# A change to a kernel

A Trainium2 kernel in raw Bass. Each change is traced through the code before it is run; then its result is given, and at the end why.

## The inputs

From the reference program:

~~~python
D_MODEL = 1024
BATCH = 1
SEQ = 1024
DEPTH = 2
ROPE_THETA = 10000.0
NORM_EPS = 1e-6
Q_BLOCK = 128
DIFF_HEADS = 4
DIFF_HEAD_DIM = 64
DIFF_QK_WIDTH = DIFF_HEADS * 2 * DIFF_HEAD_DIM
DIFF_WIDTH = DIFF_HEADS * 2 * DIFF_HEAD_DIM
DIFF_SUBLN_EPS = 1e-5
MLA_HEADS = 4
MLA_NOPE_DIM = 64
MLA_ROPE_DIM = 32
MLA_V_DIM = 64
MLA_Q_RANK = 256
MLA_KV_RANK = 128
MLA_WIDTH = MLA_HEADS * MLA_V_DIM
RET_HEADS = 4
RET_QK_DIM = 64
RET_V_DIM = 64
RET_CHUNK = 128
RET_QK_WIDTH = RET_HEADS * RET_QK_DIM
RET_WIDTH = RET_HEADS * RET_V_DIM
RET_GN_EPS = 1e-6
MIX_WIDTH = DIFF_WIDTH + MLA_WIDTH + RET_WIDTH
IN_SIZES = (DIFF_QK_WIDTH, DIFF_QK_WIDTH, DIFF_WIDTH,
            MLA_Q_RANK, MLA_KV_RANK, MLA_ROPE_DIM,
            RET_QK_WIDTH, RET_QK_WIDTH, RET_WIDTH, RET_WIDTH)
IN_COLS = sum(IN_SIZES)
FFN_HIDDEN = -(-8 * D_MODEL // (3 * 256)) * 256
kernel_name = "hybrid_diff_mla_retention_block"
_drawn_inputs = setup_inputs
def setup_inputs(seed: int = 0) -> dict:
    key = jax.random.key(seed)
    ks = jax.random.split(key, 24)
    f32 = jnp.float32
    L = DEPTH
    def dense(k, shape, fan_in):
        return jax.random.normal(k, shape, f32) * (fan_in ** -0.5)
    def gain(k, shape):
        return 1.0 + 0.01 * jax.random.normal(k, shape, f32)
    x = jax.random.normal(ks[0], (BATCH, SEQ, D_MODEL), f32)
    positions = (jnp.arange(SEQ, dtype=jnp.int32)[None, :]
                 + jax.random.randint(ks[1], (BATCH, 1), 0, 1024, dtype=jnp.int32))
    return {
        "x": x,
        "positions": positions,
        "attn_norm": gain(ks[2], (L, D_MODEL)),
        "w_in": dense(ks[3], (L, D_MODEL, IN_COLS), D_MODEL),
        "diff_lam_q1": 0.1 * jax.random.normal(ks[4], (L, DIFF_HEAD_DIM), f32),
        "diff_lam_k1": 0.1 * jax.random.normal(ks[5], (L, DIFF_HEAD_DIM), f32),
        "diff_lam_q2": 0.1 * jax.random.normal(ks[6], (L, DIFF_HEAD_DIM), f32),
        "diff_lam_k2": 0.1 * jax.random.normal(ks[7], (L, DIFF_HEAD_DIM), f32),
        "diff_subln": gain(ks[8], (L, 2 * DIFF_HEAD_DIM)),
        "mla_q_norm": gain(ks[9], (L, MLA_Q_RANK)),
        "mla_w_uq": dense(ks[10], (L, MLA_Q_RANK, MLA_HEADS * (MLA_NOPE_DIM + MLA_ROPE_DIM)), MLA_Q_RANK),
        "mla_kv_norm": gain(ks[11], (L, MLA_KV_RANK)),
        "mla_w_ukv": dense(ks[12], (L, MLA_KV_RANK, MLA_HEADS * (MLA_NOPE_DIM + MLA_V_DIM)), MLA_KV_RANK),
        "ret_gn_w": gain(ks[13], (L, RET_WIDTH)),
        "ret_gn_b": 0.01 * jax.random.normal(ks[14], (L, RET_WIDTH), f32),
        "w_out": dense(ks[15], (L, MIX_WIDTH, D_MODEL), MIX_WIDTH),
        "ffn_norm": gain(ks[16], (L, D_MODEL)),
        "w_gate": dense(ks[17], (L, D_MODEL, FFN_HIDDEN), D_MODEL),
        "w_up": dense(ks[18], (L, D_MODEL, FFN_HIDDEN), D_MODEL),
        "w_down": dense(ks[19], (L, FFN_HIDDEN, D_MODEL), FFN_HIDDEN),
        "final_norm": gain(ks[20], (D_MODEL,)),
    }
def setup_inputs(seed=0):
    import zlib
    import numpy as np
    out = dict(_drawn_inputs(seed))
    spreads = {}
    factors = {'attn_norm': 3.706,
     'diff_subln': 7.842,
     'mla_q_norm': 8.0,
     'mla_kv_norm': 8.0,
     'ret_gn_w': 8.0,
     'ret_gn_b': 8.0,
     'ffn_norm': 6.233,
     'final_norm': 5.914}
    for name, (base, spread) in spreads.items():
        noise = np.random.default_rng([zlib.crc32(name.encode()), seed]).standard_normal(out[name].shape)
        drawn = base * np.exp(spread * noise) if base else spread * noise
        out[name] = jnp.asarray(drawn.astype(out[name].dtype))
    for name, factor in factors.items():
        out[name] = (out[name] * factor).astype(out[name].dtype)
    return out
~~~

## The kernel

This version passes the check below. Parts that the changes do not touch are left out, as marked.

~~~python
import math
from contextlib import ExitStack
import numpy as np
import concourse.bass as bass
from concourse import mybir
F32 = mybir.dt.float32
F32R = mybir.dt.float32r
I32 = mybir.dt.int32
ALU = mybir.AluOpType
ACT = mybir.ActivationFunctionType
AX_X = mybir.AxisListType.X
P = 128
DEPTH = 2
SEQ = 1024
D = 1024
T = SEQ // P
KD = D // P
DESC = range(T - 1, -1, -1)
DIFF_HEADS, DIFF_DIM = 4, 64
MLA_HEADS, NOPE, ROPE, MLA_V = 4, 64, 32, 64
# ... lines 21 to 23 left out
RET_PAIRS = RET_HEADS // 2
# ... lines 25 to 41 left out
Z_MLA, Z_RET, Z_UNITS = 4 * T, 5 * T, 7 * T
ROPE_RET = 4 * T
# ... lines 44 to 46 left out
PT_RINGS = sum(groups_of_four(t) for t in range(T))
RING = 2 * KD + 4 * (T + PT_RINGS) + (T + 4 * (T + PT_RINGS)) + 2 * T + 2 * 2 * KD
PARTS = 4
# ... lines 50 to 53 left out
def diff_rings():
    ring, after = 2 * KD, {}
# ... lines 56 to 62 left out
PER = dict(
# ... lines 64 to 74 left out
    r_vlo=2 * T, r_take=2 * T, r_xz=2 * T, r_kzhi=2 * T, r_kzlo=2 * T, ri_done=2 * T, r_at=2 * T, r_athi=2 * T, r_atlo=2 * T,
# ... lines 76 to 107 left out
def hybrid_block_kernel(nc, x, positions, attn_norm, w_in, diff_lam_q1, diff_lam_k1, diff_lam_q2, diff_lam_k2,
# ... lines 109 to 116 left out
    KB = 1024
    HT, WSLOT, XREG, EREG, MREG, CREG = 0, 64 * KB, 128 * KB, 160 * KB, 176 * KB, 200 * KB
    def sb(name, shape, dt, at):
        return nc.alloc_sbuf_tensor_at(name, shape, dt, offset=base + at)
# ... lines 121 to 126 left out
    slots = [WSLOT, WSLOT + 32 * KB]
# ... lines 128 to 150 left out
    mpt_hi = [pt_hi, sb("mpt_hi1", [P, T, P], F32R, slots[1])]
    mpt_lo = [pt_lo, sb("mpt_lo1", [P, T, P], F32R, slots[1] + 4 * KB)]
    rope_a = [sb(f"rope_a{i}", [P, 4, 2, 32], F32, MREG + (8 + i) * KB) for i in range(2)]
    rope_b = [sb(f"rope_b{i}", [P, 4, 2, 32], F32, MREG + (10 + i) * KB) for i in range(2)]
    qk_rot = [sb(f"qk_rot{i}", [P, 4, 2, 64], F32, MREG + (12 + 2 * i) * KB) for i in range(2)]
    d_mx = [sb(f"d_mx{i}", [P, P], F32, MREG + 16 * KB + 512 * i) for i in range(2)]
    d_sum = [sb(f"d_sum{i}", [P, P], F32, MREG + 22 * KB + 512 * i) for i in range(2)]
    m_sum = [sb(f"m_sum{i}", [P, MLA_V], F32, slots[1] + 8 * KB + 256 * i) for i in range(2)]
    square_out = sb("square_out", [P, P], F32, MREG + 17 * KB)
    m_q = sb("m_q", [P, T, MLA_HEADS, MLA_QK], F32, MREG)
    m_k = sb("m_k", [P, T, MLA_HEADS, MLA_QK], F32, MREG + 12 * KB)
    m_z = [sb(f"m_z{u}", [P, MLA_COLS], F32, slots[1] + 16 * KB + 4 * MLA_COLS * u) for u in range(T)]
# ... lines 163 to 171 left out
    gn_w = sb("gn_w", [P, RET_W], F32, EREG + 2 * KB)
    gn_b = sb("gn_b", [P, RET_W], F32, EREG + 3 * KB)
    rt_hi = [sb(f"rt_hi{i}", [P, 3, P], F32R, HT + 12 * KB + 1536 * i) for i in range(3)]
    rt_lo = [sb(f"rt_lo{i}", [P, 3, P], F32R, HT + 17 * KB + 1536 * i) for i in range(3)]
    rk_hi = [sb(f"rk_hi{i}", [P, P], F32R, EREG + 10 * KB + 512 * i) for i in range(2)]
# ... lines 177 to 186 stand in the diff
    r_at_lo = [sb(f"r_at_lo{i}", [P, 2 * P], F32R, HT + (10 + i) * KB) for i in range(2)]
    r_st = sb("r_st", [P, P], F32, MREG + 13 * KB)
    r_sum = [sb(f"r_sum{i}", [P, 2, RET_DIM], F32, MREG + 13 * KB + 512 + 512 * i) for i in range(2)]
    r_st2 = [sb(f"r_st2{i}", [P, 2, P], F32R, HT + (27 + i) * KB) for i in range(3)]
    r_gate = [sb(f"r_gate{i}", [P, P], F32, MREG + 17 * KB + 512 * i) for i in range(6)]
    r_norm = [sb(f"r_norm{i}", [P, P], F32, MREG + 20 * KB + 512 * i) for i in range(2)]
    r_mx = [sb(f"r_mx{i}", [P, P], F32, MREG + 21 * KB + 512 * i) for i in range(2)]
    rows, rows1 = sb("rows", [P, 4, D], F32, MREG), sb("rows1", [P, 4, D], F32, EREG)
    row_square = sb("row_square", [P, D], F32, MREG + 16 * KB)
    act_hi = sb("act_hi", [P, GM, SEQ], F32R, EREG)
    act_lo = sb("act_lo", [P, GM, SEQ], F32R, EREG + 8 * KB)
    f_gate = [sb(f"f_gate{i}", [P, 512], F32, MREG + 2 * i * KB) for i in range(2)]
    f_prod = [sb(f"f_prod{i}", [P, 512], F32, MREG + (4 + 2 * i) * KB) for i in range(2)]
    final_gain = sb("final_gain", [P, D], F32, MREG + 20 * KB)
# ... lines 201 to 210 left out
    ident = keep("ident", [P, P])
# ... lines 212 to 228 left out
    xz = small(2, 4)
# ... lines 230 to 263 left out
    with ctx:
        ctx.enter_context(nc.allow_non_contiguous_dma(reason="columns of gains and positions, a few KB"))
        banks = ctx.enter_context(nc.psum_tensor("banks", [P, 8, 512], F32))
        S = {name: ctx.enter_context(nc.semaphore(name)) for name in PER}
# ... lines 268 to 276 left out
        RET_INNER, RET_STATE, RET_OUT = (0, 1), 7, (2, 3)
        def tokens(t, n=1):
            return slice(t * P, (t + n) * P)
# ... lines 280 to 283 left out
        MLA_UNITS = MLA_HEADS * T
        MLA_STEPS = range(MLA_UNITS + 3)
        RET_UNITS = RET_PAIRS * T
        ret_unit_at = {(7 if n < T else 13) + n: n for n in range(RET_UNITS)}
# ... lines 288 to 293 left out
        def _(sp):
            sp.dma_start(consts[:], const_dram).then_inc(S["const_in"], 16)
            sp.dma_start(ident[:], const_dram[:, C_IDENT:C_IDENT + P]).then_inc(S["const_in"], 16)
            sp.dma_start(xz[:], const_dram[:, C_XZ:C_XZ + 8]).then_inc(S["const_in"], 16)
            sp.dma_start(cd[:], const_dram[:, C_CD:C_CD + 2]).then_inc(S["const_in"], 16)
            sp.dma_start(pos_int[:], positions.rearrange("b (t p) -> p (b t)", p=P)).then_inc(S["pos_in"], 16)
            for half in range(2):
                tiles = slice(4 * half, 4 * half + 4)
                sp.dma_start(X[:, tiles, :], x[0].rearrange("(t p) d -> p t d", p=P)[:, tiles, :]).then_inc(S[f"x_in{half}"], 16)
            const2 = const_dram[:, C_LAM:C_LAM + 2 * DEPTH].rearrange("p (l c) -> l p c", l=DEPTH)
            mixed = mixed_dram.rearrange("(t p) d -> t p d", p=P)
            with sp.Fori(0, DEPTH) as L:
                def arrives(dst, src, name):
                    sp.dma_start(dst, src).then_inc(S[name], 16)
# ... lines 308 to 325 left out
                sp.wait_ge(S["gu_done"], L * PER["gu_done"] + GU_CREDIT)
                load_diff(0)
                sp.wait_ge(S["fd_done"], L * PER["fd_done"] + D_CREDIT)
                load_diff(1)
                sp.wait_ge(S["x_in0"], 16)
                sp.wait_ge(S["x_in1"], 16)
                sp.wait_ge(S["d_add"], L * PER["d_add"] + ADD_CREDIT)
                arrives(x_dram.rearrange("(t p) d -> p t d", p=P), X[:], "x_saved")
                def next_chunk(h):
                    sp.wait_ge(S["z_done"], L * PER["z_done"] + T * (h + 1))
# ... lines 336 to 345 left out
                def store_mixed(ready, n, t, col, width, tile, unit):
                    sp.wait_ge(S[ready], L * PER[ready] + n)
# ... lines 348 to 355 left out
                sp.wait_ge(S["z_done"], L * PER["z_done"] + Z_MLA + T)
                load_ret(0)
                for h in range(MLA_HEADS):
                    for t in DESC:
                        a = DIFF_HEADS * T + h * T + (T - 1 - t)
                        store_mixed("o_out", a + 1, t, MIX_MLA + h * MLA_V, MLA_V, m_mx[a % 2][:], a)
                        if h * T + T - 1 - t == 9:
                            sp.wait_ge(S["z_done"], L * PER["z_done"] + Z_RET + T)
                            load_ret(1)
                        if h * T + T - 1 - t == 25:
                            sp.wait_ge(S["z_done"], L * PER["z_done"] + Z_UNITS)
                            load_out(0)
                sp.wait_ge(S["pv_done"], L * PER["pv_done"] + ATT_UNITS)
                arrives(decay[:], decay_dram.rearrange("p (a n) -> p a n", a=RET_PAIRS), "ret_in")
                arrives(gn_w[:], ret_gn_w[L].partition_broadcast(P), "ret_in")
                arrives(gn_b[:], ret_gn_b[L].partition_broadcast(P), "ret_in")
# ... lines 372 to 382 stand in the diff
                            f"x_back{half}")
                wgv = w_gate[L].rearrange("(k p) n -> p k n", p=P)
                wuv = w_up[L].rearrange("(k p) n -> p k n", p=P)
                wdv = w_down[L].rearrange("(g k p) n -> g p k n", p=P, k=GM)
                def load_gu(g, m):
                    arrives(w_gu[m][2][:, 0], wgv[:, :, bass.ds(g * GROUP + m * P, P)], f"fg_in{m}")
                    arrives(w_gu[m][2][:, 1], wuv[:, :, bass.ds(g * GROUP + m * P, P)], f"fg_in{m}")
                sp.wait_ge(S["out_done"], L * PER["out_done"] + T)
                load_gu(0, 0)
                load_gu(0, 1)
                sp.wait_ge(S["out_done"], L * PER["out_done"] + 2 * T)
                arrives(w_dn[2][:], wdv[0], "fd_in")
                with sp.Fori(1, GROUPS) as g:
                    for m in range(GM):
                        sp.wait_ge(S["gu_done"], L * PER["gu_done"] + g * 4 + (2 * (m + 1) - 4 + GU_CREDIT))
                        load_gu(g, m)
                    sp.wait_ge(S["fd_done"], L * PER["fd_done"] + g * 2 * T + D_CREDIT)
                    arrives(w_dn[2][:], wdv[g], "fd_in")
            sp.wait_ge(S["gu_done"], DEPTH * PER["gu_done"] + GU_CREDIT)
            sp.dma_start(final_gain[:], final_norm.partition_broadcast(P)).then_inc(S["final_in"], 16)
            for t in range(T):
                if t < FINAL_POOL:
                    sp.wait_ge(S["y_pool"], t + 1)
                else:
                    sp.wait_ge(S["y_dve"], t + 1 - FINAL_POOL)
                sp.dma_start(out[0].rearrange("(t p) d -> t p d", p=P)[t], X[:, t, :]).then_inc(S[f"y_out{t % 4}"], 16)
            for i in range(4):
                sp.wait_ge(S[f"y_out{i}"], 16 * T // 4)
        @block.tensor
        def _(pe):
            pe.wait_ge(S["const_in"], 64)
            pe.wait_ge(S["ident_ok"], 2)
            pe.sem_inc(S["gu_done"], GU_CREDIT)
            pe.sem_inc(S["fd_done"], D_CREDIT)
# ... lines 417 to 423 left out
            with pe.Fori(0, DEPTH) as L:
                ring, freed = [0], [0]
                def ring_empty():
                    if ring[0] > freed[0]:
                        pe.wait_ge(S["tr_free"], L * PER["tr_free"] + ring[0])
# ... lines 429 to 435 left out
                def transpose_rows(tiles, ready, count, blocks=range(KD)):
                    pe.wait_ge(S[ready], L * PER[ready] + count)
                    for k in blocks:
# ... lines 439 to 441 left out
                        tr.then_inc(S["tr_done"], 1)
                def project(u, t, chunk, w, n, parts=(0, 1)):
                    if 0 in parts:
                        pe.wait_ge(S["w_hi"], L * PER["w_hi"] + PARTS * (chunk + 1))
                        pe.wait_ge(S["w_lo"], L * PER["w_lo"] + chunk + 1)
                        if u > T:
                            pe.wait_ge(S["z_free"], L * PER["z_free"] + u)
                        elif u >= 2:
                            pe.wait_ge(S["z_free"], L * PER["z_free"] + u - 1)
# ... lines 451 to 465 left out
                def diff_transpose(u):
                    pe.wait_ge(S["rope_sum"], L * PER["rope_sum"] + u + 1)
# ... lines 468 to 470 left out
                    tr.then_inc(S["tr_done"], 1)
# ... lines 472 to 493 left out
                def transpose_probs(tile, t):
                    for b in range(0, t + 1, 4):
# ... lines 496 to 498 left out
                        tr.then_inc(S["tr_done"], 1)
# ... lines 500 to 516 left out
                for a in DIFF_STEPS:
# ... lines 518 to 527 left out
                    if a >= T:
                        pe.wait_ge(S["z_free"], L * PER["z_free"] + min(DIFF_UNITS, a + T - 1))
# ... lines 530 to 532 left out
                def mla_transpose_latents(u):
# ... lines 534 to 537 left out
                    tr.then_inc(S["tr_done"], 1)
# ... lines 539 to 555 left out
                def mla_transpose(u):
# ... lines 557 to 563 left out
                    pe.transpose(bank[0:MLA_QK, P:2 * P], m_k[:, t, h, :], ident[:]).then_inc(S["tr_done"], 1)
# ... lines 565 to 602 left out
                def ret_project(a, part):
                    if a in ret_unit_at:
                        n = ret_unit_at[a]
                        project(Z_RET + n, n % T, CH_RET + n // T, w_ret, 4 * P, (part,))
                for a in MLA_STEPS:
                    if a < MLA_UNITS and a % T:
# ... lines 609 to 612 left out
                    mla_output(a - 2)
                    if a < MLA_UNITS and a % T == 0:
                        mla_scores(a)
                    if a + T < MLA_UNITS:
                        mla_transpose(a + T)
                def ret_transpose(p, t):
# ... lines 619 to 626 stand in the diff
                ret_ready = {}
                def ret_inner(p, t):
                    n = p * T + t
                    pe.wait_ge(S["tr_free"], L * PER["tr_free"] + ret_ready[n])
                    if n >= 1:
                        pe.wait_ge(S["r_at"], L * PER["r_at"] + n)
# ... lines 633 to 637 left out
                    if t < T - 1:
# ... lines 639 to 641 left out
                        pe.wait_ge(S["r_vlo"], L * PER["r_vlo"] + n + 1)
# ... lines 643 to 646 left out
                def ret_output(p, t):
# ... lines 648 to 650 left out
                    pe.wait_ge(S["r_vlo"], L * PER["r_vlo"] + n + 1)
# ... lines 652 to 674 left out
                pe.wait_ge(S["z_free"], L * PER["z_free"] + Z_UNITS)
# ... lines 676 to 695 left out
                pe.wait_ge(S["tr_free"], L * PER["tr_free"] + RING)
                pe.wait_ge(S["out_add"], L * PER["out_add"] + 2 * T)
                pe.sem_inc(S["passed"], 1)
# ... lines 699 to 727 left out
        def _(act):
# ... lines 729 to 735 left out
            with act.Fori(0, DEPTH) as L:
                ring = [0]
                def round_ring():
                    ring[0] += 1
                    act.wait_ge(S["tr_done"], L * PER["tr_done"] + ring[0])
                    return ring[0] - 1
                def round_weights(chunk, n_in, parts, whole=PARTS):
                    act.wait_ge(S[f"w_in{slot(chunk)}"], L * PER[f"w_in{slot(chunk)}"] + n_in)
                    for hi, raw in parts:
                        act.activation(hi, raw, ACT.Copy).then_inc(S["w_hi"], PARTS // whole)
# ... lines 746 to 751 left out
                def high_rows(half, gain, blocks=range(KD)):
                    for k in blocks:
                        r = round_ring()
                        act.activation(ht_hi[:, k, tokens(4 * half, 4)], banks[:, NORM_BANKS[r % 4], :], ACT.Copy,
                                       scale=gain[:, k:k + 1] if gain is not None else 1.0).then_inc(S["tr_hi"], 1)
                def weights(chunk, parts=range(PARTS)):
# ... lines 758 to 768 left out
                    step = KD // PARTS
# ... lines 770 to 781 left out
                def diff_v(u):
                    if Z_MLA <= u < Z_MLA + T:
                        act.wait_ge(S["z_done"], L * PER["z_done"] + u + 1)
                        act.activation(m_z[u - Z_MLA][:], banks[:, z_bank(u), 0:MLA_COLS], ACT.Copy).then_inc(S["z_free"], 1)
                    if 0 <= u < DIFF_UNITS:
# ... lines 787 to 789 left out
                        act.activation(dv[u % V_SLOTS][:, 0, :], banks[:, z_bank(u), 2 * P:3 * P], ACT.Copy).then_inc(S["v_hi"], 1)
                def diff_qk(u):
# ... lines 792 to 795 left out
                    act.activation(dk[:, :, tokens(t)], bank[:, 1], ACT.Copy).then_inc(S["tr_hi"], 1)
# ... lines 797 to 800 left out
                def high_probs(a, t, hi=pt_hi, behind=0):
                    for b in range(0, t + 1, 4):
# ... lines 803 to 806 left out
                        act.activation(hi[:, b:b + n, :], banks[:, TR_BANKS[r % 2], 0:n * P].rearrange("p (b n) -> p b n", n=P),
                                       ACT.Copy).then_inc(S["tr_hi"], 1)
# ... lines 809 to 841 left out
                def mla_squares(u):
                    z = m_z[u][:]
                    if u == 0:
                        act.wait_ge(S["z_free"], L * PER["z_free"] + Z_MLA + T)
# ... lines 846 to 852 left out
                def mla_high(u):
# ... lines 854 to 856 left out
                    act.activation(ct_hi[u % 2][:].rearrange("p b n -> p (b n)"), banks[:, TR_BANKS[r % 2], 0:3 * P], ACT.Copy).then_inc(S["tr_hi"], 1)
                def mla_up(u):
# ... lines 859 to 865 left out
                    act.activation(m_v[:, t, :, 0, :], kvb[:, :, NOPE:], ACT.Copy).then_inc(S["m_vhi"], 1)
                    act.activation(m_q[:, t, :, 0:NOPE], qb[:, :, 0:NOPE], ACT.Copy)
                    act.activation(m_k[:, t, :, 0:NOPE], kvb[:, :, 0:NOPE], ACT.Copy).then_inc(S["m_nope"], 1)
                def mla_qk(u):
# ... lines 870 to 872 left out
                    act.activation(mq_hi[:, tokens(t)], bank[:, 0:P], ACT.Copy, scale=MLA_SCALE)
                    act.activation(mk_hi[:, tokens(t)], bank[:, P:2 * P], ACT.Copy).then_inc(S["tr_hi"], 1)
# ... lines 875 to 883 left out
                def ret_gate_and_v(n):
# ... lines 885 to 888 left out
                    if n == 0:
                        act.wait_ge(S["z_free"], L * PER["z_free"] + Z_UNITS)
                    act.activation(rv[n % 5][:, :, 0, :], r_z[n][:, 2 * P:3 * P].rearrange("p (j d) -> p j d", j=2), ACT.Copy).then_inc(S["v_hi"], 1)
                    act.activation(r_gate[n % 6][:], r_z[n][:, 3 * P:4 * P], ACT.Silu)
                def ret_scaled(n):
                    act.wait_ge(S["rope_sum"], L * PER["rope_sum"] + ROPE_RET + n + 1)
                    if n >= 3:
# ... lines 896 to 902 stand in the diff
                    act.wait_ge(S["r_xz"], L * PER["r_xz"] + n + 1)
                    if n >= 2:
                        act.wait_ge(S["ri_done"], L * PER["ri_done"] + n - 1)
                        if rs_count(n - 1):
                            act.wait_ge(S["rs_done"], L * PER["rs_done"] + rs_count(n - 1))
                    act.activation(rk_hi[n % 2][:], r_xzt[n % 3][:, 2:4, :].rearrange("p a d -> p (a d)"), ACT.Copy)\
# ... lines 909 to 911 left out
                def ret_high(n):
# ... lines 913 to 915 left out
                    act.activation(rt_hi[n % 3][:].rearrange("p b n -> p (b n)"), banks[:, TR_BANKS[r % 2], 0:3 * P], ACT.Copy)\
                        .then_inc(S["tr_hi"], 1)
                def ret_inner(n):
                    act.wait_ge(S["r_at"], L * PER["r_at"] + n + 1)
                    if n >= 2:
                        act.wait_ge(S["ro_done"], L * PER["ro_done"] + n - 1)
                    act.activation(r_at_hi[n % 2][:], r_at[:], ACT.Copy).then_inc(S["r_athi"], 1)
                    if n % T < T - 1:
                        i = rs_count(n)
                        act.wait_ge(S["r_st"], L * PER["r_st"] + i + 1)
                        act.activation(r_st2[i % 3][:, 0, :], r_st[:], ACT.Copy).then_inc(S["r_sthi"], 1)
                for a in MLA_STEPS:
                    if 0 <= a - 1 < MLA_UNITS:
# ... lines 929 to 931 left out
                    if a in ret_unit_at:
                        n = ret_unit_at[a]
                        act.wait_ge(S["z_done"], L * PER["z_done"] + Z_RET + n + 1)
                        act.activation(r_z[n][:], banks[:, Z_BANK, :], ACT.Copy).then_inc(S["z_free"], 1)
# ... lines 936 to 958 left out
                for m in range(GM):
                    act.wait_ge(S[f"fg_in{m}"], L * PER[f"fg_in{m}"] + 32)
                    act.activation(w_gu[m][0][:], w_gu[m][2][:], ACT.Copy).then_inc(S["f_hi"], 1)
# ... lines 962 to 966 left out
                def activations(g):
                    act.wait_ge(S["fd_in"], L * PER["fd_in"] + g * 16 + 16)
                    act.activation(w_dn[0][:], w_dn[2][:], ACT.Copy).then_inc(S["f_hi"], 1)
                    for v in range(4):
# ... lines 971 to 974 left out
                        act.activation(act_hi[:, m, tokens(4 * half, 4)], f_prod[v % 2][:], ACT.Copy).then_inc(S["f_ahi"], 1)
                with act.Fori(0, GROUPS - 1) as g:
                    activations(g)
                    for m in range(GM):
                        act.wait_ge(S[f"fg_in{m}"], L * PER[f"fg_in{m}"] + g * 32 + 64)
                        act.activation(w_gu[m][0][:], w_gu[m][2][:], ACT.Copy).then_inc(S["f_hi"], 1)
                activations(GROUPS - 1)
            for t in range(T):
# ... lines 983 to 986 left out
                if 1 <= t <= FINAL_POOL:
                    act.wait_ge(S["f_rstd"], t)
                    act.activation(X[:, t - 1, :], X[:, t - 1, :], ACT.Copy, scale=row_rstd[:, t - 1:t]).then_inc(S["f_scaled"], 1)
        @block.vector
        def _(dve):
            dve.sem_inc(S["d_add"], ADD_CREDIT)
# ... lines 993 to 1017 left out
            with dve.Fori(0, DEPTH) as L:
                ring = [0]
                def low_ring():
                    ring[0] += 1
                    dve.wait_ge(S["tr_hi"], L * PER["tr_hi"] + ring[0])
# ... lines 1023 to 1045 left out
                for m in range(2):
                    if m:
                        dve.wait_ge(S["lam"], L * PER["lam"] + 1)
                    dve.tensor_tensor_reduce(lam_prod[:], lam_vec[:, 2 * m, :], lam_vec[:, 2 * m + 1, :], 1.0, 0.0, ALU.mult,
                                             ALU.add, lam_sum[:, m:m + 1]).then_inc(S["lam"], 1)
# ... lines 1051 to 1056 left out
                def rotate(z, a, b, t):
                    dve.tensor_tensor(a[:].rearrange("p v s d -> p (v s) d"), z.rearrange("p (v d) -> p v d", d=32),
                                      cos_d[:, t, :].unsqueeze(1).to_broadcast([P, 8, 32]), ALU.mult)
                    return dve.tensor_tensor(b[:], z.rearrange("p (v s d) -> p v s d", v=4, s=2)[:, :, ::-1, :],
                                             sin_d[:, t].unsqueeze(1).to_broadcast([P, 4, 2, 32]), ALU.mult)
                def diff_rotate(u):
# ... lines 1063 to 1065 left out
                    dve.wait_ge(S["v_hi"], L * PER["v_hi"] + u + 1)
                    if u >= 2:
                        dve.wait_ge(S["rope_sum"], L * PER["rope_sum"] + u - 1)
                    rotate(bank[:, 0:2 * P], rope_a[u % 2], rope_b[u % 2], tile_of(u)).then_inc(S["rope_ab"], 1)
                    v = u % V_SLOTS
                    dve.tensor_tensor(dv[v][:, 1, :], bank[:, 2 * P:3 * P], dv[v][:, 0, :].bitcast(F32), ALU.subtract)\
                        .then_inc(S["z_free"], 1)
# ... lines 1073 to 1111 left out
                def take_output(dst, bank, width):
                    dve.tensor_reduce(dst, bank[:, 0:2 * width].rearrange("p (c d) -> p d c", c=2), AX_X, ALU.add).then_inc(S["o_free"], 1)
# ... lines 1114 to 1133 left out
                def mla_latents(u):
# ... lines 1135 to 1143 left out
                    if u >= 2:
                        dve.wait_ge(S["tr_done"], L * PER["tr_done"] + ring[0])
# ... lines 1146 to 1164 left out
                def mla_low(u):
# ... lines 1166 to 1168 left out
                    dve.scalar_tensor_tensor(mq_lo[:, tokens(t)], bank[:, 0:P], MLA_SCALE, mq_hi[:, tokens(t)].bitcast(F32),
                                             ALU.mult, ALU.subtract)
                    dve.tensor_tensor(mk_lo[:, tokens(t)], bank[:, P:2 * P], mk_hi[:, tokens(t)].bitcast(F32), ALU.subtract)\
                        .then_inc(S["tr_free"], 1)
                def mla_sum(a):
                    if 0 <= a < MLA_UNITS:
# ... lines 1175 to 1178 left out
                def mla_take(a):
                    if 0 <= a < MLA_UNITS:
# ... lines 1181 to 1183 left out
                for u in range(T + 4):
                    if u >= 4:
                        mla_low(u - 4)
                    if 1 <= u <= T:
                        mla_low_latents(u - 1)
                    if u < T:
                        mla_latents(u)
# ... lines 1191 to 1210 stand in the diff
                    r = low_ring()
                    dve.tensor_tensor(rt_lo[n % 3][:].rearrange("p b n -> p (b n)"), banks[:, TR_BANKS[r % 2], 0:3 * P],
                                      rt_hi[n % 3][:].rearrange("p b n -> p (b n)").bitcast(F32), ALU.subtract).then_inc(S["tr_free"], 1)
                def ret_inner(n):
                    p = n // T
# ... lines 1216 to 1220 left out
                    dve.tensor_tensor(r_at[:].rearrange("p (j n) -> p j n", j=2), banks[:, 0:2, 0:P], decay[:, p, :].rearrange("p (j n) -> p j n", j=2), ALU.mult).then_inc(S["r_at"], 1)
                    if n % T < T - 1:
# ... lines 1223 to 1227 left out
                        if n % T == 0:
                            st = dve.tensor_copy(r_st[:], banks[:, RET_STATE, 0:P])
                        else:
                            st = dve.scalar_tensor_tensor(r_st[:], r_st[:], cd[:, p:p + 1], banks[:, RET_STATE, 0:P], ALU.mult, ALU.add)
                        st.then_inc(S["r_st"], 1)
                def ret_moments(n):
# ... lines 1234 to 1237 left out
                    dve.tensor_reduce(r_sum[b][:], banks[:, RET_OUT[0]:RET_OUT[1] + 1, 0:P].rearrange("p j (c d) -> p j d c", c=2),
                                      AX_X, ALU.add).then_inc(S["r_take"], 1)
                    dve.wait_ge(S["r_take"], L * PER["r_take"] + n + 1)
                    for j in range(2):
                        st = dve.bn_stats(bn[:, b, j, :], r_sum[b][:, j, :])
                    st.then_inc(S["r_bn"], 1)
                    dve.wait_ge(S["r_bn"], L * PER["r_bn"] + n + 1)
                    dve.sem_inc(S["passed"], 1)
                    for j in range(2):
                        st = dve.bn_aggr(mv[:, b, j, :], bn[:, b, j, :])
                    st.then_inc(S["r_mv"], 1)
                def ret_normed(n):
# ... lines 1250 to 1253 left out
                    for j in range(2):
                        st = dve.tensor_scalar(r_norm[b][:, 64 * j:64 * j + 64], r_sum[b][:, j, :],
                                               mv[:, b, j, 0:1], r_rs[:, b, j:j + 1], ALU.subtract, ALU.mult)
                    st.then_inc(S["r_on"], 1)
                for a in MLA_STEPS:
                    mla_take(a - 3)
                    if a < MLA_UNITS and a % T:
                        negated_max(2 * DIFF_UNITS + a, a, 0, tile_of(a))
                    if 0 <= a - 1 < MLA_UNITS:
                        low_probs(tile_of(a - 1), mpt_hi[(a - 1) % 2], mpt_lo[(a - 1) % 2])
                    if a < MLA_UNITS and a % T == 0:
                        negated_max(2 * DIFF_UNITS + a, a, 0, tile_of(a))
# ... lines 1266 to 1273 stand in the diff
                    if 2 <= n < RET_UNITS + 2:
                        ret_inner(n - 2)
# ... lines 1276 to 1282 stand in the diff
                    low_rows(half, None)
                for q in range(2 * T):
                    c, t = q // T, q % T
                    cols = slice(c * 512, (c + 1) * 512)
                    if q % 4 == 0 and q < T:
                        dve.wait_ge(S[f"x_back{q // 4}"], L * PER[f"x_back{q // 4}"] + 16)
                    dve.wait_ge(S["out_done"], L * PER["out_done"] + q + 1)
                    dve.tensor_tensor(X[:, t, cols], X[:, t, cols], banks[:, q % 4, :], ALU.add).then_inc(S["out_add"], 1)
# ... lines 1291 to 1294 left out
                    if q == 2 * T - 2:
                        low_rows(0, ffn_gain, range(4, KD))
# ... lines 1297 to 1301 left out
                with dve.Fori(0, GROUPS) as g:
                    for v in range(4):
# ... lines 1304 to 1310 left out
                        dve.tensor_tensor(act_lo[:, m, tokens(4 * half, 4)], f_prod[v % 2][:],
                                          act_hi[:, m, tokens(4 * half, 4)].bitcast(F32), ALU.subtract).then_inc(S["f_act"], 1)
                    for q in range(2 * T):
# ... lines 1314 to 1316 left out
                        dve.tensor_tensor(X[:, t, cols], X[:, t, cols], banks[:, 4 + q % 4, :], ALU.add).then_inc(S["d_add"], 1)
# ... lines 1318 to 1324 left out
        def _(pool):
# ... lines 1326 to 1329 left out
            with pool.Fori(0, DEPTH) as L:
                def inverse_roots(norm, groups, done):
                    for i, (start, end) in enumerate(groups):
# ... lines 1333 to 1336 left out
                        pool.sem_inc(S["passed"], 1)
                        pool.tensor_scalar(row_ms[:, cols], row_ss[:, cols], 1.0 / D, NORM_EPS, ALU.mult, ALU.add).then_inc(S["n_ms"], 1)
                        pool.wait_ge(S["n_ms"], L * PER["n_ms"] + done + i + 1)
                        inverse_root(row_rstd[:, cols], row_ms[:, cols]).then_inc(S["n_rstd"], 1)
                def weights(chunk, parts=range(PARTS)):
# ... lines 1342 to 1348 left out
                    step = KD // PARTS
                    for i in parts:
                        pool.wait_ge(S["w_hi"], L * PER["w_hi"] + PARTS * chunk + i + 1)
                        k = slice(i * step, (i + 1) * step)
                        st = pool.tensor_tensor(w[1][:, k, :], w[2][:, k, :], w[0][:, k, :].bitcast(F32), ALU.subtract)
                        if i == PARTS - 1:
                            st.then_inc(S["w_lo"], 1)
                inverse_roots(0, [(0, 4), (4, T)], 0)
                weights(0)
                def rotation(n, a, b, dst, copies):
                    pool.wait_ge(S["rope_ab"], L * PER["rope_ab"] + n + 1)
                    a, b = (x[:].rearrange("p v s d -> p v (s d)").unsqueeze(2).to_broadcast([P, 4, copies, 64]) for x in (a, b))
                    return pool.tensor_tensor(dst[:] if copies > 1 else dst[:].unsqueeze(2), a, b, ALU.add)
                def diff_rotation(u):
                    if not 0 <= u < DIFF_UNITS:
                        return
                    if u >= 2:
                        pool.wait_ge(S["tr_done"], L * PER["tr_done"] + qk_ring[u - 2])
                    rotation(u, rope_a[u % 2], rope_b[u % 2], qk_rot[u % 2], 2).then_inc(S["rope_sum"], 1)
                def diff_root(a):
# ... lines 1369 to 1372 left out
                    pool.sem_inc(S["passed"], 1)
                    pool.tensor_scalar(o_ms[:, b], o_ss[:, b], 1.0 / (2 * DIFF_DIM), SUBLN_EPS, ALU.mult, ALU.add).then_inc(S["o_ms"], 1)
# ... lines 1375 to 1384 left out
                for a in DIFF_STEPS:
# ... lines 1386 to 1389 left out
                    elif a == (CH_UKV - 2) * T + 1:
                        pool.wait_ge(S["w_in1"], L * PER["w_in1"] + 16 * 10)
                        pool.sem_inc(S["passed"], 1)
# ... lines 1393 to 1397 left out
                def mla_roots(t):
# ... lines 1399 to 1401 left out
                    pool.sem_inc(S["passed"], 1)
                    pool.tensor_scalar(m_msq[:, b, 0:1], m_ss[:, b, 0:1], 1.0 / Q_RANK, NORM_EPS, ALU.mult, ALU.add)
                    pool.tensor_scalar(m_msq[:, b, 1:2], m_ss[:, b, 1:2], 1.0 / KV_RANK, NORM_EPS, ALU.mult, ALU.add).then_inc(S["m_ms"], 2)
# ... lines 1405 to 1411 left out
                    pool.tensor_tensor(m_k[:, t, :, NOPE:], mk_a[:].rearrange("p s d -> p (s d)").unsqueeze(1).to_broadcast([P, MLA_HEADS, ROPE]),
                                       mk_b[:].rearrange("p s d -> p (s d)").unsqueeze(1).to_broadcast([P, MLA_HEADS, ROPE]), ALU.add)\
                        .then_inc(S["m_krope"], 1)
                def mla_q_rotation(t):
                    u = T - 1 - t
                    pool.wait_ge(S["m_qab"], L * PER["m_qab"] + u + 1)
                    pool.tensor_tensor(m_q[:, t, :, NOPE:], mq_a[:].rearrange("p h s d -> p h (s d)"), mq_b[:].rearrange("p h s d -> p h (s d)"),
                                       ALU.add).then_inc(S["m_qrope"], 1)
# ... lines 1420 to 1424 left out
                for step in range(MLA_UNITS + 3):
                    a = step - 3
                    if a >= 0:
                        pool.wait_ge(S["inv_sum"], L * PER["inv_sum"] + DIFF_UNITS + a + 1)
                        pool.wait_ge(S[f"mix_out{a % 2}"], L * PER[f"mix_out{a % 2}"] + 16 * ((DIFF_UNITS + a) // 2))
# ... lines 1430 to 1435 stand in the diff
                def rs_count(n):
                    return n - n // T
                def ret_low_k(n):
                    b = n % 2
                    pool.wait_ge(S["r_kzhi"], L * PER["r_kzhi"] + n + 1)
                    pool.tensor_tensor(rk_lo[b][:], r_xzt[n % 3][:, 2:4, :].rearrange("p a d -> p (a d)"), rk_hi[b][:].bitcast(F32), ALU.subtract)\
                        .then_inc(S["r_kzlo"], 1)
                def ret_inner(n):
                    pool.wait_ge(S["r_athi"], L * PER["r_athi"] + n + 1)
                    pool.tensor_tensor(r_at_lo[n % 2][:], r_at[:], r_at_hi[n % 2][:].bitcast(F32), ALU.subtract).then_inc(S["r_atlo"], 1)
# ... lines 1446 to 1450 left out
                def ret_root(n):
                    b = n % 2
                    pool.wait_ge(S["r_mv"], L * PER["r_mv"] + n + 1)
                    pool.sem_inc(S["passed"], 1)
                    pool.tensor_scalar(r_ms[:, b, :], mv[:, b, :, 1], GN_EPS, None, ALU.add).then_inc(S["r_ms"], 1)
                    pool.wait_ge(S["r_ms"], L * PER["r_ms"] + n + 1)
                    inverse_root(r_rs[:, b, :], r_ms[:, b, :]).then_inc(S["r_rstd"], 1)
                def ret_finish(n):
# ... lines 1459 to 1465 left out
                    pool.tensor_tensor(r_mx[b][:], r_mx[b][:], gn_b[:, cols], ALU.add).then_inc(S["r_gb"], 1)
# ... lines 1467 to 1492 left out
            for t in range(T):
                col = slice(t, t + 1)
                pool.wait_ge(S["f_sq"], t + 1)
                pool.tensor_scalar(row_ms[:, col], row_ss[:, col], 1.0 / D, NORM_EPS, ALU.mult, ALU.add).then_inc(S["f_ms"], 1)
# ... lines 1497 to 1523 left out
~~~

## The check

Each version is built for the chip and then run in the instruction-level simulator with its race detector on. The run must end, and the outputs must be finite and agree with the reference within bounds. A version can fail by a data race, a semaphore race, a deadlock, NaN or inf, wrong values, a read of memory that it has not written, or a refusal by the build. The simulator fills memory that was never written with NaN and refuses most reads of bytes that still belong to an earlier tile.

## Change 1, to the kernel above

~~~diff
--- before.py
+++ after.py
@@ -177,10 +177,10 @@
     rk_lo = [sb(f"rk_lo{i}", [P, P], F32R, EREG + 11 * KB + 512 * i) for i in range(2)]
     rv = [sb(f"rv{i}", [P, 2, 2, RET_DIM], F32R, HT + (22 + i) * KB) for i in range(5)]
     r_z = [sb(f"r_z{n}", [P, 4 * P], F32, slots[1] + (16 + 2 * n) * KB if n < T else
-              slots[1] + (10 + 2 * (n - T)) * KB if n < T + 3 else MREG + 2 * (n - T - 3) * KB) for n in range(2 * T)]
-    r_ab = [(sb(f"r_a{i}", [P, 4, 2, 32], F32, HT + (38 + 2 * i) * KB),
-             sb(f"r_b{i}", [P, 4, 2, 32], F32, HT + (39 + 2 * i) * KB)) for i in range(3)]
-    r_rot = [sb(f"r_rot{i}", [P, 4, 64], F32, HT + (32 + i) * KB) for i in range(3)]
+              slots[1] + (12 + 2 * (n - T)) * KB if n < T + 2 else MREG + (2 * (n - T - 3) if n > T + 2 else 10) * KB)
+           for n in range(2 * T)]
+    r_ab = (sb("r_a", [P, 4, 2, 32], F32, slots[1] + 8 * KB + 512), sb("r_b", [P, 4, 2, 32], F32, slots[1] + 9 * KB + 512))
+    r_rot = [z[:, 0:2 * P].rearrange("p (v d) -> p v d", v=4) for z in r_z]
     r_xzt = [sb(f"r_xzt{i}", [P, 4, 64], F32, HT + (35 + i) * KB) for i in range(3)]
     r_at = sb("r_at", [P, 2 * P], F32, MREG + 10 * KB)
     r_at_hi = [sb(f"r_at_hi{i}", [P, 2 * P], F32R, HT + (8 + i) * KB) for i in range(2)]
@@ -372,11 +372,13 @@
                 sp.wait_ge(S["mix_out0"], L * PER["mix_out0"] + PER["mix_out0"])
                 sp.wait_ge(S["mix_out1"], L * PER["mix_out1"] + PER["mix_out1"])
                 arrives(mixed_rows[:, :, 0:MIX_RET], mixed_dram.rearrange("(t p) d -> p t d", p=P)[:, :, 0:MIX_RET], "mix_in")
-                sp.wait_ge(S["v_hi"], L * PER["v_hi"] + ROPE_RET + T + 3)
-                sp.wait_ge(S["r_vlo"], L * PER["r_vlo"] + T + 3)
-                sp.wait_ge(S["rope_ab"], L * PER["rope_ab"] + ROPE_RET + T + 3)
+                sp.wait_ge(S["r_xz"], L * PER["r_xz"] + T + 2)
+                sp.wait_ge(S["r_vlo"], L * PER["r_vlo"] + T + 2)
+                sp.sem_inc(S["passed"], 1)
+                sp.wait_ge(S["tr_done"], L * PER["tr_done"] + RING - 2 * 2 * KD - RET_UNITS + T + 2)
                 load_out(1)
                 sp.wait_ge(S["x_saved"], L * PER["x_saved"] + 16)
+                sp.sem_inc(S["passed"], 1)
                 for half in range(2):
                     sp.wait_ge(S["tr_done"], L * PER["tr_done"] + RING - 2 * 2 * KD + (half + 1) * KD)
                     arrives(X[:, 4 * half:4 * half + 4, :], x_dram.rearrange("(t p) d -> p t d", p=P)[:, 4 * half:4 * half + 4, :],
@@ -619,8 +621,8 @@
                     n = p * T + t
                     pe.wait_ge(S["r_xz"], L * PER["r_xz"] + n + 1)
                     bank = take_ring()
-                    pe.transpose(bank[:, tokens(0)], r_rot[n % 3][:, 0:2, :].rearrange("p a d -> p (a d)"), ident[:])
-                    pe.transpose(bank[:, tokens(1)], r_rot[n % 3][:, 2:4, :].rearrange("p a d -> p (a d)"), ident[:])
+                    pe.transpose(bank[:, tokens(0)], r_rot[n][:, 0:2, :].rearrange("p a d -> p (a d)"), ident[:])
+                    pe.transpose(bank[:, tokens(1)], r_rot[n][:, 2:4, :].rearrange("p a d -> p (a d)"), ident[:])
                     pe.transpose(bank[:, tokens(2)], r_xzt[n % 3][:, 0:2, :].rearrange("p a d -> p (a d)"), ident[:])\
                         .then_inc(S["tr_done"], 1)
                     ret_ready[n] = ring[0]
@@ -896,7 +898,7 @@
                         act.wait_ge(S["tr_done"], L * PER["tr_done"] + ret_ring + n - 2)
                         act.wait_ge(S["r_kzlo"], L * PER["r_kzlo"] + n - 2)
                     for i in range(4):
-                        st = act.activation(r_xzt[n % 3][:, i, :], r_rot[n % 3][:, i, :], ACT.Copy, scale=xz[:, n // T, i:i + 1])
+                        st = act.activation(r_xzt[n % 3][:, i, :], r_rot[n][:, i, :], ACT.Copy, scale=xz[:, n // T, i:i + 1])
                     st.then_inc(S["r_xz"], 1)
                 ret_ring = RING - 2 * 2 * KD - 2 * T
                 def ret_high_k(n):
@@ -1191,20 +1193,14 @@
                     if 2 <= u < T + 2:
                         mla_up(u - 2)
                 def ret_rotate(n):
-                    if n == 0:
-                        dve.wait_ge(S["z_free"], L * PER["z_free"] + Z_UNITS)
-                    if n >= 3:
-                        dve.wait_ge(S["rope_sum"], L * PER["rope_sum"] + ROPE_RET + n - 2)
-                    rotate(r_z[n][:, 0:2 * P], r_ab[n % 3][0], r_ab[n % 3][1], n % T).then_inc(S["rope_ab"], 1)
+                    dve.wait_ge(S["z_free"], L * PER["z_free"] + Z_RET + n + 1)
+                    if n:
+                        dve.wait_ge(S["rope_sum"], L * PER["rope_sum"] + ROPE_RET + n)
+                    rotate(r_z[n][:, 0:2 * P], r_ab[0], r_ab[1], n % T).then_inc(S["rope_ab"], 1)
+                def ret_low_v(n):
                     dve.wait_ge(S["v_hi"], L * PER["v_hi"] + ROPE_RET + n + 1)
                     dve.tensor_tensor(rv[n % 5][:, :, 1, :], r_z[n][:, 2 * P:3 * P].rearrange("p (j d) -> p j d", j=2),
                                       rv[n % 5][:, :, 0, :].bitcast(F32), ALU.subtract).then_inc(S["r_vlo"], 1)
-                    if n >= 3:
-                        dve.wait_ge(S["tr_done"], L * PER["tr_done"] + ring[0])
-                        dve.wait_ge(S["r_xz"], L * PER["r_xz"] + n - 2)
-                    dve.wait_ge(S["rope_ab"], L * PER["rope_ab"] + ROPE_RET + n + 1)
-                    dve.tensor_tensor(r_rot[n % 3][:], r_ab[n % 3][0][:].rearrange("p v s d -> p v (s d)"),
-                                      r_ab[n % 3][1][:].rearrange("p v s d -> p v (s d)"), ALU.add).then_inc(S["rope_sum"], 1)
                 def rs_count(n):
                     return n - n // T
                 def ret_low(n):
@@ -1266,8 +1262,10 @@
                     if a + T < MLA_UNITS:
                         mla_low(a + T)
                     mla_sum(a - 1)
+                    if a - 1 in ret_unit_at:
+                        ret_rotate(ret_unit_at[a - 1])
                     if a > MLA_UNITS:
-                        ret_rotate(a - MLA_UNITS - 1)
+                        ret_low_v(a - MLA_UNITS - 1)
                 for n in range(1, RET_UNITS + 4):
                     if 1 <= n <= RET_UNITS:
                         ret_low(n - 1)
@@ -1276,7 +1274,7 @@
                     if n >= 4:
                         ret_normed(n - 4)
                     if n + 1 < RET_UNITS:
-                        ret_rotate(n + 1)
+                        ret_low_v(n + 1)
                     if 3 <= n < RET_UNITS + 3:
                         ret_moments(n - 3)
                 for half in range(2):
@@ -1430,6 +1428,11 @@
                         pool.wait_ge(S["o_free"], L * PER["o_free"] + DIFF_UNITS + a + 1)
                         pool.tensor_tensor(m_mx[a % 2][:], m_sum[a % 2][:], inv_sum[:, a % 4, 0:1].to_broadcast([P, MLA_V]), ALU.mult)\
                             .then_inc(S["o_out"], 1)
+                    if step - 1 in ret_unit_at:
+                        n = ret_unit_at[step - 1]
+                        pool.wait_ge(S["rope_ab"], L * PER["rope_ab"] + ROPE_RET + n + 1)
+                        pool.tensor_tensor(r_rot[n], r_ab[0][:].rearrange("p v s d -> p v (s d)"),
+                                           r_ab[1][:].rearrange("p v s d -> p v (s d)"), ALU.add).then_inc(S["rope_sum"], 1)
                     for p in range(RET_PAIRS):
                         if 0 <= step - ROUND_RET[p] < PARTS:
                             weights(CH_RET + p, [step - ROUND_RET[p]])
~~~

### Trace

**Step 1. Hunks.**
- SBUF: `r_z[8]` and `r_z[9]` go to `slots[1]` + 12 and 14 KB, `r_z[10]` to `MREG`. `r_ab` becomes one pair, and `r_rot` becomes a view of `r_z[n][:, 0:256]`. `r_at` stays as context.
- SP: the waits before `load_out(1)` use T + 2 and add `r_xz` and `tr_done`.
- PE `ret_transpose` and ACT `ret_scaled` read `r_rot[n]`.
- DVE: `ret_rotate` loses the sum, and the low half of v becomes `ret_low_v`.
- DVE loops: rotation moves into `MLA_STEPS`, and `ret_low_v` takes the old call places.
- Pool: it writes `r_rot[n]` and increments `rope_sum`.

**Step 2. Addresses of r_z.** Each is 512 fp32, 2 KB per partition. Units 0 to 7 stay at `slots[1]` + 16 to 32 KB. Unit 8 is at 12 to 14 KB and unit 9 at 14 to 16 KB. For n = 10, `n < T + 2` is 10 < 10, false, and `n > T + 2` is also false, so the offset is `MREG` + 10 KB, covering 10 to 12 KB. For n = 11 to 15 the offsets are `MREG` + 0, 2, 4, 6, 8 KB.

**Step 3. The new r_a and r_b.** Each holds 256 fp32, 1 KB, at `slots[1]` + 8.5 to 9.5 and 9.5 to 10.5 KB. Do they meet `m_sum`? It covers 8 to 8.5 KB (two of 256 bytes). `mpt_lo1` covers 4 to 8 KB and `r_z[8]` starts at 12 KB. No printed overlap among live MLA-phase buffers.

**Step 4. Do r_z[10] and m_q collide?** `m_q` is 8 × 4 × 96 × 4 = 12 KB at `MREG` + 0, 1536 bytes per tile. Bytes 10 to 12 KB belong to tiles 6 and 7. `ret_unit_at` puts unit 10 at step 13 + 10 = 23. The last head's tile 7 is unit 24, transposed by `mla_transpose(a + T)` at a = 16, and tile 6 at a = 17. PE projects unit 10 at a = 23, after both, and ACT writes `r_z[10]` only after `z_done` for it. This one is clear.

**Step 5. What else stands at MREG + 10 KB?** The context line is `r_at = sb("r_at", [P, 2 * P], F32, MREG + 10 * KB)`: 1 KB, 10 to 11 KB. `r_rot[10]` is `r_z[10][:, 0:2 * P]`: also 1 KB from 10 KB. The two are the same bytes, entirely. In the old layout `r_z[10]` was at `slots[1]` + 14 KB and the last `MREG` one ended at 10 KB, so `r_at` was free of it.

**Step 6. Are the lifetimes apart?** Pool writes `r_rot[10]` at step 24, inside the MLA loop. It is read by `act.activation(r_xzt[n % 3]..., r_rot[n]...)` for n = 10, and by the first two transposes of unit 10 on PE. DVE writes `r_at` in `ret_inner(n - 2)`: the loop's n = 2 gives unit 0, n = 9 gives unit 7, n = 10 gives unit 8. ACT cannot scale unit 10 before `tr_done` has passed unit 7's transposes, and every unit writes `r_at` with `dve.tensor_tensor(r_at[:]..., ALU.mult).then_inc(S["r_at"], 1)`.

Do writes of early units come before the reads? PE's `ret_inner` waits for `r_at` at n, so the units advance in step, and the triple `r_xzt` lets scaling run only a few units ahead. Unit 0's product is thus stored on the bytes of `r_rot[10]` before unit 10 is read. The rotated q and k of unit 10 are lost, and masked scores stand in their place.

**Step 7. Is the overlap ordered?** Pool's write of `r_rot[10]` comes before DVE's first `r_at`: `ret_rotate(11)` waits for `rope_sum` at `ROPE_RET + 11`, earlier in DVE's order. The readers are the question. `ret_transpose(10)` waits only for `r_xz` at 11 and for its ring bank. It stands in PE's queue between the inner products of two units m and m + 1. Unit m's `ri_done` lets DVE write `r_at` for m, and PE asks for that write only at `pe.wait_ge(S["r_at"], ... + n)` of unit m + 1. No printed wait puts DVE's write m on one side of the transpose; only ACT's order could, through `r_xz`.

ACT's `ret_scaled(10)` has the same shape: it waits for `rope_sum`, `tr_done` and `r_kzlo`, none of which names `r_at`. The call orders of ACT and PE in this phase are left out, as are lines 1216 to 1220. A chance chain through them could order every pair; then the loss of step 6 would appear as wrong values. The Trainium skill's overview page says engines are independent and ordered only by semaphores, so an unnamed pair is a hazard.

**Step 8. The rest of r_z[10].** Columns 256 to 511 lie at 11 to 12 KB, beyond `r_at`. V and gate survive. The fault is confined to q and k of pair 1, tile 2. The k part also feeds the state through `r_xzt`, so later tiles suffer too.

**Step 9. Single r_ab.** DVE's unit n waits for `rope_sum` at `ROPE_RET + n`, so unit n − 1's Pool sum has finished reading. Pool waits for `rope_ab` at n + 1 before overwriting `r_z[n]`, hence after DVE's read. Closed both ways. Does Pool's in-place write touch v? It writes columns 0 to 255 only; `ret_low_v` reads 256 to 383.

**Step 10. Deadlock.** DVE at step a handles the unit of a − 1 and Pool handles the same at step a. For n = 0 this is step 8. ACT's copy at step 7 needs PE's projection, not a later rotation. `rope_sum` for unit n is awaited one unit later. No cycle in the printed lines. `ret_low_v` covers units 0 and 1 at a = 33 and 34, then 2 to 15 for n = 1 to 14; each comes once.

**Step 11. load_out(1).** Units 0 to 9 alone remain in slot 1. SP waits for `r_xz` 10, `r_vlo` 10 and `tr_done` through the tenth unit. The `r_ab` pair in that slot was last read at Pool's step 29; the full `mix_out` waits come from stores that follow Pool's `o_out` at step 34. The Silu reads' order against `r_xz` on ACT is not shown.

**Step 12. Operand legality.** Pool touches SBUF only. Transposes and activations read plain SBUF views with the partition in dim 0. Nothing refused.

**Step 13. Weighing.** `r_z[10]` and `r_at` share 1 KB while both are live. A failure is expected on any schedule. The race detector should name DVE's `r_at` write against ACT's or PE's read of `r_rot[10]` first. Wrong values are second, should the hidden call order happen to order every pair.

Verdict before the run: it fails with a data race (chance of passing: 4 in 100).

### Result

The version read memory that it had not written, or went out of bounds.

~~~text
RuntimeError: Attempt to read data for sbuf tensor r_z10_174 (id: 131) accessed memory that's potentially conflicting with
  - r_at_185 (line 120, 
~~~

## Trying a fix

Steps 5 and 6 found this: r_z10_174 is `r_z[10]` at `MREG` + 10 to 12 KB, and r_at_185 holds the first of those two kilobytes. The message is cut after "line 120, ". The repair needs separate bytes for `r_at`; the old `r_ab` range is vacated.

~~~diff
--- before.py
+++ after.py
@@ -183,5 +183,5 @@
     r_rot = [z[:, 0:2 * P].rearrange("p (v d) -> p v d", v=4) for z in r_z]
     r_xzt = [sb(f"r_xzt{i}", [P, 4, 64], F32, HT + (35 + i) * KB) for i in range(3)]
-    r_at = sb("r_at", [P, 2 * P], F32, MREG + 10 * KB)
+    r_at = sb("r_at", [P, 2 * P], F32, HT + 38 * KB)
     r_at_hi = [sb(f"r_at_hi{i}", [P, 2 * P], F32R, HT + (8 + i) * KB) for i in range(2)]
     r_at_lo = [sb(f"r_at_lo{i}", [P, 2 * P], F32R, HT + (10 + i) * KB) for i in range(2)]
~~~

`r_at` takes `HT` + 38 to 39 KB, where the old `r_a0` stood in the same phase; `r_xzt` ends at 38 KB. `ret_rotate(15)` has waited for `z_free` at `Z_UNITS` before the first product, so projections are over. The rows rebuilt in `HT` likely come after the last product is used. The main risks are that later reuse and a hidden neighbour of the new `r_a`, `r_b` or of 11 to 12 KB in `MREG`. Chance of passing: 80 in 100.

The patched version passed the check.

The pass confirms that the shared kilobyte was the fault the check refused; the patched version was not run on a chip. The patch cures it: `r_at` has its own bytes, no wait is added, and the single `r_ab`, the in-place rotation and the earlier rotation all stay. It gives up only 1 KB of the freed `HT` range. The forecast's remark on the rows rebuilt in `HT` rested on left-out lines. No printed place shows the same slip.

## Why change 1 failed

The deciding rule is the check's: it refuses most reads of bytes that belong to another tensor. By the code a chip would be harmed: decayed scores would replace rotated q and k. Before change 1 `r_z[10]` stood at `slots[1]` + 14 KB, away from `r_at`.

The trace in hindsight. Steps 5 and 6 found the overlap and the loss, but step 13 ranked a race first, with wrong values behind it. It passed over the stated rule that the simulator refuses most reads of bytes still belonging to another tile.

Step 7 is right that the waits of ACT's `ret_scaled(10)` do not name `r_at`, but it stops there and treats the unnamed pair as a hazard. It is false that ordered pairs would appear as wrong values: this checker refuses the read first. Before scaling unit 10, ACT waits for `r_kzlo` at 8. That needs `rk_hi` of unit 7, whose ACT code waits for `ri_done` at 6, and PE's sixth inner product first waits for `r_at` at 5. At least five writes of `r_at` therefore precede unit 10's scaling and its transposes, so a read of foreign bytes is to be expected, and the message shows one. PE's increment of `ri_done` stands in left-out lines; this count takes it to follow each unit's inner product. Whether later writes of `r_at` also race with those reads was not shown by the run.

Step 6 reached the right order from a loose reason, PE's `r_at` wait and the triple `r_xzt`; the `r_kzlo` and `ri_done` waits, which it does not name, complete the chain. The possible race of step 7 falls away in the patched version, since `r_at` no longer shares bytes with `r_z[10]`.

To carry over. When a change moves a buffer, or one entry of a buffer list, compare its byte range with every buffer there whose live time meets its own. If waits put the other buffer's write before the read, expect this checker in most cases to report a foreign read, not a race: it refuses most such reads, not all.
